# A change to a kernel

A Trainium2 kernel in raw Bass for eight cores. Each change is traced through the code before it is run; then its result is given, and at the end why.

## The inputs

From the reference program:

~~~python
D_MODEL = 1024
BATCH = 8
SEQ = 2048
DEPTH = 2
DEC_BATCH = 128
DEC_SEQ = 4
PAST_LEN = 16384
HEAD_DIM = 64
N_HEADS = D_MODEL // 128
N_KV_HEADS = 2
Q_GROUP = N_HEADS // N_KV_HEADS
WINDOW = 128
ATTN_WIDTH = N_HEADS * HEAD_DIM
KV_WIDTH = N_KV_HEADS * HEAD_DIM
SSM_WIDTH = D_MODEL // 2
GROUP_CH = 16
SSM_GROUPS = SSM_WIDTH // GROUP_CH
SSM_STATE = 64
D_FF = 4 * D_MODEL
IN_COLS = ATTN_WIDTH + 2 * KV_WIDTH + SSM_WIDTH + 2 * D_MODEL
EPS = 1e-6
DT_MIN = 0.001
DT_MAX = 0.1
NEG_INF = -1e30
def setup_inputs(seed: int = 0) -> dict:
    key = jax.random.key(seed)
    ks = jax.random.split(key, 32)
    f32 = jnp.float32
    nrm = lambda k, shape, s: jax.random.normal(k, shape, f32) * s
    rows = min(WINDOW, PAST_LEN)
    L, G, P, GC = DEPTH, SSM_GROUPS, SSM_STATE, GROUP_CH
    n_idx = jnp.arange(P, dtype=f32)
    return {
        'x_prompt': nrm(ks[0], (BATCH, SEQ, D_MODEL), 1.0),
        'x_sample': nrm(ks[1], (DEC_BATCH, DEC_SEQ, D_MODEL), 1.0),
        'cache_k': nrm(ks[2], (L, DEC_BATCH, rows, N_KV_HEADS, HEAD_DIM), 1.0),
        'cache_v': nrm(ks[3], (L, DEC_BATCH, rows, N_KV_HEADS, HEAD_DIM), 1.0),
        'state_ssm_re': nrm(ks[4], (L, DEC_BATCH, G, P), 0.5),
        'state_ssm_im': nrm(ks[5], (L, DEC_BATCH, G, P), 0.5),
        'norm1_g': 1.0 + nrm(ks[6], (L, D_MODEL), 0.02),
        'w_in': nrm(ks[7], (L, D_MODEL, IN_COLS), D_MODEL ** -0.5),
        'b_gate': nrm(ks[8], (L, 2 * D_MODEL), 0.01),
        'q_norm_g': 1.0 + nrm(ks[9], (L, HEAD_DIM), 0.02),
        'k_norm_g': 1.0 + nrm(ks[10], (L, HEAD_DIM), 0.02),
        'attn_sinks': nrm(ks[11], (L, N_HEADS), 0.5),
        'lam_re': -0.5 + nrm(ks[12], (L, G, P), 0.01),
        'lam_im': math.pi * n_idx + nrm(ks[13], (L, G, P), 0.01),
        'log_step': jax.random.uniform(ks[14], (L, G), f32, math.log(DT_MIN), math.log(DT_MAX)),
        'b_re': nrm(ks[15], (L, G, P, GC), (2 * GC) ** -0.5),
        'b_im': nrm(ks[16], (L, G, P, GC), (2 * GC) ** -0.5),
        'c_re': nrm(ks[17], (L, G, GC, P), P ** -0.5),
        'c_im': nrm(ks[18], (L, G, GC, P), P ** -0.5),
        'd_skip': nrm(ks[19], (L, SSM_WIDTH), 1.0),
        'w_glu': nrm(ks[20], (L, SSM_WIDTH, SSM_WIDTH), SSM_WIDTH ** -0.5),
        'b_glu': nrm(ks[21], (L, SSM_WIDTH), 0.01),
        'w_attn_o': nrm(ks[22], (L, ATTN_WIDTH, D_MODEL), ATTN_WIDTH ** -0.5),
        'w_ssm_o': nrm(ks[23], (L, SSM_WIDTH, D_MODEL), SSM_WIDTH ** -0.5),
        'w_out': nrm(ks[24], (L, D_MODEL, D_MODEL), D_MODEL ** -0.5),
        'norm2_g': 1.0 + nrm(ks[25], (L, D_MODEL), 0.02),
        'w_up': nrm(ks[26], (L, D_MODEL, D_FF), D_MODEL ** -0.5),
        'w_down': nrm(ks[27], (L, D_FF, D_MODEL), D_FF ** -0.5),
    }
~~~

## The kernel

This version passes the check below. Parts that the changes do not touch are left out, as marked.

~~~python
# ... lines 1 to 3 stand in the diff
import concourse.bass as bass
import concourse.mybir as mybir
from concourse.bass_utils import run_bass_kernel_spmd
F32 = mybir.dt.float32
BF16 = mybir.dt.bfloat16
I32 = mybir.dt.int32
AF = mybir.ActivationFunctionType
ALU = mybir.AluOpType
NCORES = 8
# ... lines 13 to 16 left out
L = 2
# ... lines 18 to 23 left out
P_G1, P_G2, P_BG, P_QKG, P_ESK, P_ESX, P_DSK, P_BGL, P_END = 0, 16, 32, 64, 68, 76, 84, 116, 124
# ... lines 25 to 30 left out
A_OFF = {}
# ... lines 32 to 38 left out
    def up(self, name, n=1):
        self.v[name] = self.v.get(name, 0) + n
        return self.v[name]
    def at(self, name):
        return self.v.get(name, 0)
# ... lines 44 to 47 left out
    def wait_ge(self, sem, value):
        if value > self.had.get(id(sem), 0):
            self.had[id(sem)] = value
            self.engine.wait_ge(sem, value)
def bc_mid(ap2, n):
    return ap2.unsqueeze(1).to_broadcast([ap2.shape[0], n, ap2.shape[1]])
def bc_last(ap2, n):
    return ap2.unsqueeze(2).to_broadcast([ap2.shape[0], ap2.shape[1], n])
def subs_of(b):
    return [(0, 512)] if b < 3 else [(0, 256), (256, 320)]
def width_of(b):
    return 512 if b < 3 else 576
FSUBS = [(0, 0, 512), (1, 512, 512), (2, 1024, 512), (3, 1536, 288), (3, 1824, 288)]
FUNITS = [(c, s) for c in range(8) for s in range(5)]
# ... lines 62 to 64 left out
def chunk_of(kind, i):
    if kind in ("ga", "gs", "out", "u", "q"):
        return kind + str(i // 2)
# ... lines 68 to 81 stand in the diff
        units = qk_units(b)
        for x, unit in enumerate(units):
# ... lines 84 to 103 left out
        yield from tiles(b, "so", range(4))
        for i in range(4, 8):
# ... lines 106 to 117 stand in the diff
            for m in range(8):
                yield ("dn", x - 1, m)
def make_plan():
    num, loads, last = {}, [], []
    count = 0
    for l in range(L):
        mine = {}
        def use(key, load):
            if key not in mine:
                mine[key] = len(loads)
# ... lines 128 to 134 stand in the diff
            if name is not None:
                use((b, name), ("a", l, b, name) + CHUNK[name])
# ... lines 137 to 143 stand in the diff
            if kind != "n2":
                c = FUNITS[x][0]
# ... lines 146 to 148 left out
NUM, LOADS, LAST = make_plan()
# ... lines 150 to 164 left out
        for kind, idx in (("gs", range(4)), ("glu", range(4)), ("so", range(4))):
# ... lines 166 to 177 left out
def sum_banks(blk):
    return ([6], [7], [5], [5, 4])[blk]
def build_program():
    nc = bass.Bass("TRN2", target_bir_lowering=False)
    def din(name, shape, dt=F32):
        return nc.dram_tensor(name, list(shape), dt, kind="ExternalInput").ap()
    def dout(name, shape, dt=F32):
        return nc.dram_tensor(name, list(shape), dt, kind="ExternalOutput").ap()
# ... lines 186 to 193 left out
    tab_p = din("tab_p", [L, 128, 48])
    tab_b = din("tab_b", [L, 128, 1024])
    tab_c = din("tab_c", [L, 128, 1024])
# ... lines 197 to 212 left out
    with stack:
# ... lines 214 to 217 left out
        PSUM = stack.enter_context(nc.psum_tensor("PS", [128, 8, 512], F32))
        X = sb("X", [128, 8, NT])
        WR = [sb("wr%d" % i, [128, 2048], BF16) for i in range(RING)]
        BM = sb("BM", [128, 2, 16, 128], BF16)
        CM = sb("CM", [128, 2, 16, 128], BF16)
        TM = sb("TM", [128, 16, 128], BF16)
# ... lines 224 to 227 left out
        ident = sb("ident", [128, 128])
# ... lines 229 to 232 left out
        MAGT = sb("MAGT", [128, 16, 128])
        H = sb("H", [128, 2, 8, 130], BF16)
        HM = sb("HM", [128, 2, 16])
# ... lines 236 to 238 left out
        TS = sb("TS", [128, 26, 16])
        TKI = sb("TKI", [128, 32], I32)
        XNS = [sb("XN%d" % i, [128, 8, 512 + 64 * i], BF16) for i in range(2)]
        SQ = [sb("SQ%d" % i, [128, 576], BF16) for i in range(2)]
        RS = sb("RS", [128, 576])
        def scope(prefix, shapes):
            st = ExitStack()
            out = {}
            for name, (shape, dt) in shapes.items():
                out[name] = st.enter_context(nc.sbuf_tensor(prefix + name, list(shape), dt))
            return st, out
# ... lines 250 to 253 left out
        sc2, A2 = scope("a_", dict(
            GA=([128, 8, 576], BF16), PT=([128, 2, 1152], BF16), Xc0=([128, 2, 512], BF16), Xc1=([128, 2, 512], BF16),
# ... lines 256 to 267 stand in the diff
        GA, PT, Ma, Mb = (A2[k] for k in ("GA", "PT", "Ma", "Mb"))
# ... lines 269 to 287 left out
# ... lines 288 to 296 stand in the diff
# ... lines 297 to 301 left out
        x0_in = [sem("x0_in%d" % i) for i in range(4)]
        tabx_in = sem("tabx_in")
        eb_made = sem("eb_made")
        blk_in = sem("blk_in")
        x_in = [sem("x_in%d" % i) for i in range(4)]
        tab_in = sem("tab_in")
        tab_step = sem("tab_step")
        tab_act = sem("tab_act")
        ph_step = sem("ph_step")
        bx_turned = sem("bx_turned")
        bm_out = sem("bm_out")
        k_lag = sem("k_lag")
        set_up = sem("set_up")
        pool_up = sem("pool_up")
        w_in = [sem("w_in%d" % i) for i in range(RING)]
        mm_done = sem("mm_done")
# ... lines 318 to 374 left out
        relu_done = sem("relu_done")
        hf_done = sem("hf_done")
        acc_done = sem("acc_done")
# ... lines 378 to 381 left out
        def fence(e, n):
            e.drain().then_inc(fence_in, 1)
            e.wait_ge(fence_in, FENCED * n.up("fence"))
# ... lines 385 to 388 left out
        tab_mark = {}
        def sp_program(sp):
# ... lines 391 to 398 left out
            for i in range(4):
                sp.wait_ge(x0_in[i], 16)
            def keep(names):
                for name in names:
                    li = sorted(KEPT)[n.up("kept") - 1]
# ... lines 404 to 409 stand in the diff
                    w.wait_ge(yg_in, n.at("yg_in"))
                    w.wait_ge(yg_in2, n.at("yg_in"))
                for i in range(2):
                    for d in range(4):
                        sp.dma_start(out=UP[32 * d:32 * d + 32, i::4, 0:128],
                                     in_=u_home(b)[32 * i:32 * i + 32, :, 128 * d:128 * d + 128]).then_inc(up_in, 16)
                        if b == 3:
# ... lines 417 to 434 stand in the diff
# ... lines 435 to 462 left out
                    if b == 3:
                        w.wait_ge(hs_step, 8 * (l + 1))
                        sp.dma_start(out=hs[l], in_=HS_flat).then_inc(hs_out, 16)
                        w.wait_ge(hc_step, tab_mark["hc", l])
                        sp.dma_start(out=hp[l].rearrange("p (c s) -> p c s", c=2), in_=HC[:, :, :]).then_inc(hp_out, 16)
# ... lines 468 to 477 stand in the diff
# ... lines 478 to 485 left out
        def pe_program(pe):
            n, w = Count(), Waiter(pe)
            occ = {}
            def claim(bank):
                if bank in occ:
                    w.wait_ge(*occ[bank])
# ... lines 492 to 501 left out
            def square_sums(piece, subs, banks):
                w.wait_ge(sq_done, n.up("sq"))
                for bank, (o, wd) in zip(banks, subs):
                    if piece == 0:
                        claim(bank)
                    mm = pe.matmul(PSUM[:, bank, 0:wd], lhsT=oned[:, :], rhs=SQ[piece % 2][:, o:o + wd], start=(piece == 0), stop=(piece == 7))
                mm.then_inc(mm_done, 1)
                n.up("mm")
# ... lines 510 to 534 stand in the diff
                    w.wait_ge(up_in2, n.at("up"))
                claim(6)
                claim(7)
                for i in range(4):
                    s = 4 * gi + i
                    pe.matmul(PSUM[:, 6, i * 128:(i + 1) * 128], lhsT=BM[:, 0, s, :], rhs=UP[:, s, 0:128], start=True, stop=True)
                    mm = pe.matmul(PSUM[:, 7, i * 128:(i + 1) * 128], lhsT=BM[:, 1, s, :], rhs=UP[:, s, 0:128], start=True, stop=True)
                mm.then_inc(x_done, 1)
                occ[6] = occ[7] = (xev_done, n.up("xev"))
# ... lines 544 to 586 left out
            def values(h):
                hp_ = h % 2
                bank = 4 + hp_
                w.wait_ge(eb_done, n.up("eb"))
                w.wait_ge(v_out, n.at("v"))
                claim(bank)
                out, Pt = PSUM[:, bank, :], PT[:, hp_, 0:1024].rearrange("p (t c) -> p t c", t=4)
                for t in (0, 2, 1):
                    pe.matmul(out[:, 128 * t:128 * t + 256], lhsT=VTO[:, 1 + t, hp_, :], rhs=Pt[:, t, :], start=(t == 0), stop=False)
                pe.matmul(out[:, 384:512], lhsT=VTO[:, 4, hp_, :], rhs=Pt[:, 3, 0:128], start=False, stop=False)
                pe.matmul(out[:, 0:128], lhsT=VTO[:, 0, hp_, :], rhs=Pt[:, 3, 128:256], start=False, stop=True).then_inc(pv_done, 1)
# ... lines 598 to 644 left out
            def block(l, b):
                subs, ns, units = subs_of(b), len(subs_of(b)), qk_units(b)
                XN = XNS[b % 2]
# ... lines 648 to 657 left out
                for x, (kind, i, si) in enumerate(units):
# ... lines 659 to 666 left out
                    if x:
# ... lines 668 to 673 stand in the diff
                    for k in range(8):
                        mm = pe.matmul(PSUM[:, bank, t * 128:(t + 1) * 128], lhsT=XN[:, k, 128 * t:128 * t + 128], rhs=Wkv[:, k, 128:256],
                                       start=(k == 0), stop=(k == 7))
                mm.then_inc(mm_done, 1)
                n.up("mm")
                occ[bank] = (v_out, n.up("v"))
                if b == 3:
                    bank = UNIT_BANKS[(len(units) + 1) % 4]
                    claim(bank)
# ... lines 683 to 690 stand in the diff
# ... lines 691 to 778 left out
            def ffn(l):
# ... lines 780 to 787 left out
                for x in range(len(FUNITS) + 1):
                    if x < len(FUNITS):
# ... lines 790 to 793 left out
                        if c == 0 and s < 4:
# ... lines 795 to 803 stand in the diff
                        c, s = FUNITS[x - 1]
                        blk, o, wd = FSUBS[s]
                        if s == 0:
                            W["dn", c] = [weights(4), weights(4)]
# ... lines 808 to 822 stand in the diff
                    square_sums(piece, subs_of(1), sum_banks(1))
                for b in range(4):
                    block(l, b)
# ... lines 826 to 834 stand in the diff
                return act.activation(out=out, in_=in_, func=AF.Copy)
            def sq_piece(number, blk, piece):
                c0, wd = 512 * blk, width_of(blk)
                w.wait_ge(mm_done, n.at("sums%d" % (piece % 2)))
                act.activation(out=SQ[piece % 2][:, 0:wd], in_=X[:, piece, c0:c0 + wd], func=AF.Square).then_inc(sq_done, 1)
                n.v["sums%d" % (piece % 2)] = number
            def rs(num7, subs, banks):
                w.wait_ge(mm_done, num7)
                w.wait_ge(xn_done, 8 * n.at("norms"))
                for bank, (o, wd) in zip(banks, subs):
                    act.activation(out=RS[:, o:o + wd], in_=PSUM[:, bank, 0:wd], func=AF.Ln, bias=EPS).then_inc(rs_ln, 1)
                for si, (o, wd) in enumerate(subs):
                    w.wait_ge(rs_ln, n.up("rs_ln"))
                    act.activation(out=RS[:, o:o + wd], in_=RS[:, o:o + wd], func=AF.Exp, scale=-0.5).then_inc(rs_done, 1)
                n.up("norms")
            def tables_first(l):
                w.wait_ge(tab_in, 16 * (l + 1))
                act.activation(out=TS[:, 2, :], in_=TS[:, 2, :], func=AF.Exp).then_inc(tab_act, 1)
            def tables_trig(l):
                w.wait_ge(tab_step, tab_mark["T1", l])
# ... lines 855 to 866 stand in the diff
                        w.wait_ge(mm_done, NUM[l, b, "u", i, si])
# ... lines 868 to 873 left out
            def states(g, gi):
                w.wait_ge(x_done, n.up("x"))
                if gi >= 2:
                    w.wait_ge(h_done, 4 * g + gi - 1)
                elif g > 0:
                    w.wait_ge(h_done, 4 * g)
                copy(Xc[gi % 2][:, :, :], PSUM[:, 6:8, :]).then_inc(xev_done, 1)
            def block(l, b):
# ... lines 882 to 904 left out
                for x in range(len(units)):
                    square(x)
                    if x:
# ... lines 908 to 913 stand in the diff
# ... lines 914 to 917 left out
                if b == 3:
                    if l > 0:
                        w.wait_ge(vf_out, 32 * l)
                    copy(VF[:, 0:128], vv[:, 3, :]).then_inc(vf_done, 1)
                copy(VTO[:, 1:5, 1, 64:128], vv[:, :, 64:128]).then_inc(v_out, 1)
                if b == 3:
                    vb = UNIT_BANKS[(len(units) + 1) % 4]
                    w.wait_ge(mm_done, num("vs", 0))
# ... lines 926 to 933 stand in the diff
# ... lines 934 to 1028 left out
            def ffn(l):
# ... lines 1030 to 1034 left out
                for x, (c, s) in enumerate(FUNITS):
# ... lines 1036 to 1038 left out
                    for j in range(4):
                        i = n.up("up")
# ... lines 1041 to 1047 stand in the diff
            act.wait_ge(par_in, 32)
            act.activation(out=par[:, P_ESK:P_DSK], in_=par[:, P_ESK:P_DSK], func=AF.Exp).then_inc(eb_made, 1)
            act.wait_ge(bias_in, 32)
# ... lines 1051 to 1071 stand in the diff
                    act.wait_ge(biasp_in, 16)
                    act.activation(out=EB[:, :, :].rearrange("p h c -> p (h c)"), in_=BIASP, func=AF.Exp).then_inc(eb_made, 1)
                    w.wait_ge(eb_made, 4)
                for b in range(4):
                    if l == 0 and b < 2:
                        w.wait_ge(x_in[b + 2], 16)
# ... lines 1078 to 1085 stand in the diff
                return dve.tensor_tensor(out=out, in0=a, in1=b, op=o)
            def stt(out, a, s, b, o0, o1):
                return dve.scalar_tensor_tensor(out=out, in0=a, scalar=s, in1=b, op0=o0, op1=o1)
            def norm(dst, blk, gcol, tiles=range(8)):
                c0, wd = 512 * blk, width_of(blk)
                if tiles[0] == 0:
                    w.wait_ge(rs_done, n.up("rs", len(subs_of(blk))))
                for k in tiles:
                    stt(dst(k), X[:, k, c0:c0 + wd], par[:, gcol + k:gcol + k + 1], RS[:, 0:wd], ALU.mult, ALU.mult).then_inc(xn_done, 1)
            def then(inst, mark=None):
                x = n.up("tab")
                inst.then_inc(tab_step, 1)
                if mark is not None:
                    tab_mark[mark] = x
                dve.wait_ge(tab_step, x)
# ... lines 1101 to 1104 left out
            def C_(out, a, mark=None):
                then(dve.tensor_copy(out=out, in_=a), mark)
# ... lines 1107 to 1115 left out
            def tables_angles(l):
# ... lines 1117 to 1125 left out
                S_(M1, ANG, math.pi, ALU.is_gt)
# ... lines 1127 to 1132 stand in the diff
                T_(T2_, SN, CS, ALU.mult)
# ... lines 1134 to 1160 left out
                T_(T1_, AP[1, 1], LR, ALU.mult)
# ... lines 1162 to 1189 stand in the diff
                    Ar, Ai = bc_last(AP[0, k], 32), bc_last(AP[1, k], 32)
# ... lines 1191 to 1201 stand in the diff
                for d0 in range(4):
                    for k in range(4 - d0):
                        d1 = d0 + k
# ... lines 1205 to 1210 stand in the diff
                j = n.up("qk")
# ... lines 1212 to 1342 left out
            def step(l, b, gi, m=1):
                if (l, b, gi) not in run:
                    run[l, b, gi] = ssm_pieces(4 * l + b, gi)
                for _ in range(m):
                    next(run[l, b, gi], None)
            def block(l, b):
                g = 4 * l + b
# ... lines 1350 to 1360 stand in the diff
                    for x in range(len(units)):
# ... lines 1362 to 1478 left out
            def ffn(l):
                def norm2(blk):
# ... lines 1481 to 1486 stand in the diff
                    blk, o, wd = FSUBS[s]
                    if c == 0 and s < 2:
                        norm2(s + 2)
                    for m in range(8):
                        i = n.up("dn")
                        w.wait_ge(mm_done, NUM[l, 9, "dn", x, m])
                        xv = X[:, m, o:o + wd]
# ... lines 1494 to 1499 stand in the diff
            dve.wait_ge(par_in, 32)
            for l in range(L):
                c = P_QKG + 2 * l
# ... lines 1503 to 1523 stand in the diff
                while n.at("load") < min(upto, len(LOADS)):
# ... lines 1525 to 1556 left out
            def phases(l):
                P4c, P4s = TS[:, 24, :], TS[:, 25, :]
                def then(inst):
                    x = n.up("ph")
                    inst.then_inc(ph_step, 1)
                    pool.wait_ge(ph_step, x)
                def T_(out, a, b, o):
                    then(pool.tensor_tensor(out=out, in0=a, in1=b, op=o))
                w.wait_ge(tab_step, tab_mark["P4", l])
                then(pool.tensor_copy(out=PHc32[:, :, 0], in_=P4c))
                then(pool.tensor_copy(out=PHs32[:, :, 0], in_=P4s))
                m = 1
                while m < 128:
                    for lo in range(0, m, 32):
                        k = min(32, m - lo)
# ... lines 1572 to 1589 stand in the diff
# ... lines 1590 to 1624 left out
            def ffn(l):
                base = PLACE["up", l, 0, 0]
                load(base + 6)
                for x, (c, s) in enumerate(FUNITS):
                    blk, o, wd = FSUBS[s]
                    if x >= 2:
                        w.wait_ge(mm_done, NUM[l, 9, "dn", x - 2, 7])
                    for j in range(4):
                        i = n.up("up")
# ... lines 1634 to 1639 stand in the diff
                        load(base + 4 * (c - 1) + 10)
                    if l < L - 1 and 8 <= x < 8 + len(A_CHUNKS):
                        name, k, cols = A_CHUNKS[x - 8]
                        part = slice(A_OFF[name], A_OFF[name] + k * cols)
                        pool.dma_start(out=wab[l + 1][:, part], in_=wa[l + 1][:, part]).then_inc(wab_cast, 16)
# ... lines 1645 to 1663 stand in the diff
# ... lines 1664 to 1672 left out
    ident = np.eye(128, dtype=np.float32)
    blk = np.zeros((128, 128), np.float32)
# ... lines 1675 to 1703 left out
    return dict(c_ident=ident, c_blk64=blk, c_biasp=biasp.reshape(128, 2048), c_biasc=biasc, c_biasnf=biasnf)
# ... lines 1705 to 1716 left out
        part = dict(u=m[:, 768:1280], kv=m[:, 512:768], q=m[:, 0:512][:, qperm], ga=m[:, 1280:2304], gs=m[:, 2304:3328],
                    ao=w_ao[l][qperm], glu=w_glu[l], so=w_so[l], out=w_out[l])
# ... lines 1719 to 1743 left out
    sp = lambda a: a.reshape(16, 128).T
    tab_p = np.zeros((L, 128, 48), np.float32)
    tab_b = np.zeros((L, 128, 2, 16, 2, 16), np.float32)
    tab_c = np.zeros((L, 128, 2, 16, 2, 16), np.float32)
# ... lines 1748 to 1762 left out
    states = [f(inp['state_ssm_re']).reshape(L, 128, 16, 128), f(inp['state_ssm_im']).reshape(L, 128, 16, 128)]
# ... lines 1764 to 1805 left out
~~~

## The check

Each version is built for the chip and then run in the instruction-level simulator with its race detector on. The run must end, and the outputs must be finite and agree with the reference within bounds. A version can fail by a data race, a semaphore race, a deadlock, NaN or inf, wrong values, a read of memory that it has not written, or a refusal by the build. The simulator fills memory that was never written with NaN and refuses most reads of bytes that still belong to an earlier tile.

## Change 1, to the kernel above

~~~diff
--- before.py
+++ after.py
@@ -1,3 +1,4 @@
+import itertools
 import math
 import numpy as np
 from contextlib import ExitStack
@@ -68,14 +69,15 @@
     if kind in ("ao", "so"):
         return kind + str(i // 4)
     return {"k": "kv", "v": "kv", "vs": "kv", "glu": "glu"}.get(kind)
-def mixing_items():
+def mixing_items(l):
     def tiles(b, kind, idx):
         for i in idx:
             for si in range(len(subs_of(b))):
                 yield (b, kind, i, si)
     for b in (0, 1):
-        for piece in range(8):
-            yield (b, "ss", piece, 0)
+        if b == 1 or l == 0:
+            for piece in range(8):
+                yield (b, "ss", piece, 0)
         if b == 0:
             yield from tiles(0, "u", range(4))
     for b in range(4):
@@ -106,12 +108,15 @@
             yield from tiles(b, "gs", [i])
             yield from tiles(b, "so", [i])
     yield from tiles(3, "out", range(8))
-def ffn_items():
+NEXT_SUMS = (37, 38)
+def ffn_items(l):
     yield ("n2", 0, 0)
     for x in range(len(FUNITS) + 1):
         if x < len(FUNITS):
             for j in range(4):
                 yield ("up", x, j)
+                if l < L - 1 and x in NEXT_SUMS:
+                    yield ("ss", 4 * (x - NEXT_SUMS[0]) + j, 0)
             if x < 3:
                 yield ("n2", x + 1, 0)
         if x >= 1:
@@ -128,7 +133,7 @@
                 loads.append(load)
                 last.append(0)
             last[mine[key]] = count
-        for b, kind, i, si in mixing_items():
+        for b, kind, i, si in mixing_items(l):
             count += 1
             num[l, b, kind, i, si] = count
             name = chunk_of(kind, i)
@@ -137,7 +142,11 @@
             if kind == "sav":
                 use((b, "ck"), ("cache", l, 0, "ck", 1, 2048))
                 use((b, "cv"), ("cache", l, 1, "cv", 1, 2048))
-        for kind, x, j in ffn_items():
+        for kind, x, j in ffn_items(l):
+            if kind == "ss":
+                count += 1
+                num[l + 1, 0, "ss", x, 0] = count
+                continue
             for piece in range(8 if kind == "n2" else 1):
                 count += 1
                 num[l, 9, kind, x, piece if kind == "n2" else j] = count
@@ -256,12 +265,12 @@
             Ma=([128, 2, 512], BF16), Mb=([128, 2, 512], BF16), Y10=([128, 512], BF16), Y11=([128, 512], BF16),
             T10=([128, 512], BF16), T11=([128, 512], BF16)))
         sc2.close()
-        sc2, TB = scope("t_", dict(BX=([128, 2, 16, 128], F32), Bi=([128, 2, 512], F32), Ci=([128, 2, 512], F32)))
+        sc2, TB = scope("t_", dict(BX0=([128, 16, 128], F32), BX1=([128, 16, 128], F32), Bi=([128, 2, 512], F32), Ci=([128, 2, 512], F32)))
         sc2.close()
         sc.close()
         sc, B = scope("b_", dict(
             XN2=([128, 8, 1600], BF16), H0=([128, 4, 512], BF16), H1=([128, 4, 512], BF16), R0=([128, 512], BF16),
-            R1=([128, 512], BF16)))
+            R1=([128, 512], BF16), BX0=([128, 16, 128], F32), Bi=([128, 2, 512], F32)))
         sc.close()
         UY, R2, KT, VTO, VS, UP = (A1[k] for k in ("UY", "R2", "KT", "VTO", "VS", "UP"))
         RSq = [A1["RSq0"], A1["RSq1"]]
@@ -288,9 +297,16 @@
         SA, SBt = ma_f[:, 0:256], ma_f[:, 256:512]
         PHc32 = CM[:, :, :, :].rearrange("p a s j -> p (a s j)").bitcast(F32).rearrange("p (s j) -> p s j", s=16)
         PHs32 = xn_flat[1][:, 0:4096].bitcast(F32).rearrange("p (s j) -> p s j", s=16)
-        PQ = UP[:, :, :].rearrange("p s j -> p (s j)")[:, 0:2048].bitcast(F32).rearrange("p (t s j) -> p t s j", t=2, s=16)
         r2_flat = R2[:, :, :].rearrange("p a b -> p (a b)")
-        TQ1, TQ2 = r2_flat[:, 0:1024].bitcast(F32), r2_flat[:, 1024:2048].bitcast(F32)
+        up_flat = UP[:, :, :].rearrange("p s j -> p (s j)").bitcast(F32)
+        h_flat = H[:, :, :, :].rearrange("p a s j -> p (a s j)").bitcast(F32)
+        bm_flat = BM[:, :, :, :].rearrange("p a s j -> p (a s j)").bitcast(F32)
+        PQ = [f[:, 0:1024].rearrange("p (t s j) -> p t s j", t=2, s=16) for f in (up_flat, h_flat)]
+        TQ1 = [r2_flat[:, 0:1024].bitcast(F32), bm_flat[:, 0:512]]
+        TQ2 = [r2_flat[:, 1024:2048].bitcast(F32), bm_flat[:, 512:1024]]
+        CI_IN = [TB["Ci"], bm_flat[:, 1024:2048].rearrange("p (c n) -> p c n", c=2)]
+        BI_IN = [TB["Bi"], B["Bi"]]
+        BXS = [[TB["BX0"], TB["BX1"]], [B["BX0"], MAGT]]
         def u_home(b):
             return UY if b == 0 else R2
         BIASP = MAGT[:, :, :].rearrange("p s j -> p (s j)")
@@ -404,6 +420,9 @@
                     assert LOADS[li][3] == name
                     w.wait_ge(w_in[li % RING], 16 * (li // RING + 1))
                     sp.dma_start(out=wab[0][:, A_OFF[name]:A_OFF[name] + 2048], in_=WR[li % RING][:, :]).then_inc(wab_out[li % RING], 16)
+            def table_inputs(l):
+                sp.dma_start(out=BI_IN[l][:, :, :], in_=tab_b[l].rearrange("p (c n) -> p c n", c=2)).then_inc(tabx_in, 16)
+                sp.dma_start(out=CI_IN[l][:, :, :], in_=tab_c[l].rearrange("p (c n) -> p c n", c=2)).then_inc(tabx_in, 16)
             def turn_u(b):
                 w.wait_ge(u_out, n.up("u", 4 * len(subs_of(b))))
                 if b > 0:
@@ -417,18 +436,16 @@
                             sp.dma_start(out=UP[32 * d:32 * d + 32, i::4, 128:144],
                                          in_=u_home(b)[32 * i:32 * i + 32, :, 512 + 16 * d:528 + 16 * d]).then_inc(up_in, 16)
             for l in range(L):
-                if l > 0:
-                    sp.dma_start(out=TS[:, 0:3, :], in_=tab_p[l].rearrange("p (a s) -> p a s", a=3)).then_inc(tab_in, 16)
-                sp.dma_start(out=TB["Bi"][:], in_=tab_b[l].rearrange("p (c n) -> p c n", c=2)).then_inc(tabx_in, 16)
-                sp.dma_start(out=TB["Ci"][:], in_=tab_c[l].rearrange("p (c n) -> p c n", c=2)).then_inc(tabx_in, 16)
                 if l == 0:
+                    table_inputs(0)
                     for b in range(1, 4):
                         c0, wd = b * 512, width_of(b)
                         sp.dma_start(out=X[:, :, c0:c0 + wd], in_=xt[:, :, c0:c0 + wd]).then_inc(x_in[b], 16)
                         if b == 1:
                             sp.dma_start(out=BIASP, in_=c_biasp[:, :]).then_inc(biasp_in, 16)
                     keep(("u0", "u1", "kv", "q0", "q1"))
-                w.wait_ge(ph_step, tab_mark["ph", l])
+                if l == 0:
+                    w.wait_ge(ph_step, tab_mark["ph", l])
                 turn_u(0)
                 for b in range(4):
                     g = 4 * l + b
@@ -468,10 +485,11 @@
                         w.wait_ge(hs_out, 16 * (l + 1))
                         w.wait_ge(hp_out, 16 * (l + 1))
                 fence(sp, n)
+                if l < L - 1:
+                    sp.dma_start(out=TS[:, 0:3, :], in_=tab_p[l + 1].rearrange("p (a s) -> p a s", a=3)).then_inc(tab_in, 16)
+                    table_inputs(l + 1)
                 sp.dma_start(out=kso[l], in_=cache_k[l][:, 4:128, :]).then_inc(shift_out, 16)
                 sp.dma_start(out=vso[l], in_=cache_v[l][:, 4:128, :]).then_inc(shift_out, 16)
-                if l < L - 1:
-                    fence(sp, n)
             for s, (blk, o, wd) in enumerate(FSUBS):
                 sp.wait_ge(acc_done, 8 * (len(FUNITS) * L - 5 + s + 1))
                 sp.dma_start(out=yt[:, :, o:o + wd], in_=X[:, :, o:o + wd]).then_inc(y_out, 16)
@@ -510,25 +528,25 @@
                 if piece == 7:
                     for bank in banks[:len(subs)]:
                         occ[bank] = (rs_ln, n.up("rs_ln"))
-            def tables(l):
-                BX, Ci = TB["BX"], TB["Ci"]
+            def turn_bx(l, c, gi):
                 w.wait_ge(tab_step, tab_mark["BX", l])
-                for c in range(2):
-                    for gi in range(4):
-                        bank = 7 - (4 * c + gi) % 2
-                        claim(bank)
-                        for i in range(4):
-                            tr = pe.transpose(out=PSUM[:, bank, i * 128:(i + 1) * 128], in_=BX[:, c, 4 * gi + i, :], identity=ident[:, :])
-                        tr.then_inc(bx_turned, 1)
-                        occ[bank] = (bm_out, n.up("bm"))
+                bank = 7 - (4 * c + gi) % 2
+                claim(bank)
+                for i in range(4):
+                    tr = pe.transpose(out=PSUM[:, bank, i * 128:(i + 1) * 128], in_=BXS[l][c][:, 4 * gi + i, :], identity=ident[:, :])
+                tr.then_inc(bx_turned, 1)
+                occ[bank] = (bm_out, n.up("bm"))
+            def lag_table(l, part):
                 w.wait_ge(tab_step, tab_mark["nCi", l])
-                claim(7)
-                for s in range(16):
+                if part == 0:
+                    claim(7)
+                for s in range(8 * part, 8 * part + 8):
                     for c in range(2):
-                        mm = pe.matmul(PSUM[:, 7, 32 * s:32 * s + 32], lhsT=BX[:, c, s, :], rhs=Ci[:, c, 32 * s:32 * s + 32],
+                        mm = pe.matmul(PSUM[:, 7, 32 * s:32 * s + 32], lhsT=BXS[l][c][:, s, :], rhs=CI_IN[l][:, c, 32 * s:32 * s + 32],
                                        start=(c == 0), stop=(c == 1))
-                mm.then_inc(k_lag, 1)
-                occ[7] = (tab_step, tab_mark["TM", l])
+                if part == 1:
+                    mm.then_inc(k_lag, 1)
+                    occ[7] = (tab_step, tab_mark["TM", l])
             def ssm_x(b, gi):
                 if gi == 0:
                     w.wait_ge(up_in, n.up("up", 128 * (2 if b == 3 else 1)))
@@ -668,6 +686,8 @@
                         stat(x - 1)
                     if x == 1 and b > 0:
                         ssm_x(b, 1)
+                    if b == 0 and l > 0 and x in (1, 4):
+                        ssm_x(b, x // 4)
                 bank = UNIT_BANKS[len(units) % 4]
                 claim(bank)
                 for t in range(4):
@@ -683,8 +703,12 @@
                     group(PSUM[0:64, bank, 0:128], [(XN[:, k, 512:576], Wkv[:, k, 128:256]) for k in range(8)])
                     occ[bank] = (v_out, n.up("v"))
                 stat(len(units) - 1)
-                if b == 0:
-                    tables(l)
+                if b == 0 and l == 0:
+                    for c in range(2):
+                        for gi in range(4):
+                            turn_bx(l, c, gi)
+                    lag_table(l, 0)
+                    lag_table(l, 1)
                     ssm_x(b, 0)
                     ssm_x(b, 1)
                 Wo = None
@@ -795,9 +819,11 @@
                             w.wait_ge(xn_done, 8 * n.up("norms"))
                         for j in range(4):
                             i = n.up("up_mm")
-                            if i > 3:
-                                w.wait_ge(relu_done, i - 3)
+                            claim(i % 3)
                             group(PSUM[:, i % 3, 0:wd], [(cols(W["up", c][j // 2], j, k, 2), x2(blk, k, o, wd)) for k in range(8)])
+                            occ[i % 3] = (relu_done, i)
+                            if l < L - 1 and x in NEXT_SUMS:
+                                square_sums(4 * (x - NEXT_SUMS[0]) + j, subs_of(0), sum_banks(0))
                         if c == 0 and s < 3:
                             norm2(s + 1)
                     if x >= 1:
@@ -808,15 +834,21 @@
                         w.wait_ge(hf_done, 4 * n.up("hf"))
                         for m in range(8):
                             i = n.up("dn_mm")
-                            if i > 3:
-                                w.wait_ge(acc_done, i - 3)
+                            claim(3 + i % 3)
                             group(PSUM[:, 3 + i % 3, 0:wd], [(cols(W["dn", c][m // 4], m, j, 4), Hf[(x - 1) % 2][:, j, 0:wd]) for j in range(4)])
+                            occ[3 + i % 3] = (acc_done, i)
+                    if l < L - 1 and x in (25, 26):
+                        lag_table(l + 1, x - 25)
+                    if l < L - 1 and 29 <= x < 33:
+                        for k in range(2 * (x - 29), 2 * (x - 29) + 2):
+                            turn_bx(l + 1, k // 4, k % 4)
             w.wait_ge(set_up, 3)
             w.wait_ge(blk_in, 16)
             w.wait_ge(par_in, 32)
             for l in range(L):
-                for piece in range(8):
-                    square_sums(piece, subs_of(0), sum_banks(0))
+                if l == 0:
+                    for piece in range(8):
+                        square_sums(piece, subs_of(0), sum_banks(0))
                 for _ in project_u(0):
                     pass
                 for piece in range(8):
@@ -826,9 +858,6 @@
                 fence(pe, n)
                 occ.clear()
                 ffn(l)
-                assert n.at("mm") == max(v for k, v in NUM.items() if k[0] == l)
-                if l < L - 1:
-                    fence(pe, n)
         def act_program(act):
             n, w = Count(), Waiter(act)
             def copy(out, in_):
@@ -855,12 +884,9 @@
                 act.activation(out=TS[:, 3, :], in_=TS[:, 4, :], func=AF.Exp).then_inc(tab_act, 1)
                 w.wait_ge(tab_step, tab_mark["ANG", l])
                 act.activation(out=TS[:, 10:12, :], in_=TS[:, 6:8, :], func=AF.Sin).then_inc(tab_act, 1)
-            def tables_bm(l):
-                for c in range(2):
-                    for gi in range(4):
-                        x = n.up("bx")
-                        w.wait_ge(bx_turned, x)
-                        copy(BM[:, c, 4 * gi:4 * gi + 4, :], PSUM[:, 7 - (4 * c + gi) % 2, :].rearrange("p (s j) -> p s j", s=4)).then_inc(bm_out, 1)
+            def tables_bm(c, gi):
+                w.wait_ge(bx_turned, n.up("bx"))
+                copy(BM[:, c, 4 * gi:4 * gi + 4, :], PSUM[:, 7 - (4 * c + gi) % 2, :].rearrange("p (s j) -> p s j", s=4)).then_inc(bm_out, 1)
             def u_copies(l, b):
                 for i in range(4):
                     for si, (o, wd) in enumerate(subs_of(b)):
@@ -908,6 +934,8 @@
                         root(x - 1)
                     if x == 1 and b > 0:
                         states(g, 1)
+                    if b == 0 and l > 0 and x in (1, 4):
+                        states(g, x // 4)
                 w.wait_ge(mm_done, num("v", 0))
                 vb = UNIT_BANKS[len(units) % 4]
                 vv = PSUM[:, vb, :].rearrange("p (t c) -> p t c", t=4)
@@ -926,8 +954,10 @@
                     copy(VF[0:64, 128:256], PSUM[0:64, vb, 0:128]).then_inc(vf_done, 1)
                     copy(VS[:, :], PSUM[0:64, vb, 0:128]).then_inc(v_out, 1)
                 root(len(units) - 1)
-                if b == 0:
-                    tables_bm(l)
+                if b == 0 and l == 0:
+                    for c in range(2):
+                        for gi in range(4):
+                            tables_bm(c, gi)
                     states(g, 0)
                     states(g, 1)
                 def exps(h):
@@ -1041,7 +1071,25 @@
                         w.wait_ge(mm_done, NUM[l, 9, "up", x, j])
                         if i > 2:
                             w.wait_ge(hf_done, i - 2)
+                        if l < L - 1 and (x, j) == (NEXT_SUMS[0], 0):
+                            w.wait_ge(acc_done, 8 * 36)
+                            for piece in range(2):
+                                sq_piece(NUM[l + 1, 0, "ss", piece, 0], 0, piece)
                         act.activation(out=B["R%d" % (j % 2)][:, 0:wd], in_=PSUM[:, i % 3, 0:wd], func=AF.Relu).then_inc(relu_done, 1)
+                        if l < L - 1 and x in NEXT_SUMS:
+                            piece = 4 * (x - NEXT_SUMS[0]) + j + 2
+                            if piece < 8:
+                                sq_piece(NUM[l + 1, 0, "ss", piece, 0], 0, piece)
+                    if l < L - 1:
+                        if x == 3:
+                            tables_first(l + 1)
+                        if x == 6:
+                            tables_trig(l + 1)
+                        if 30 <= x < 34:
+                            for k in range(2 * (x - 30), 2 * (x - 30) + 2):
+                                tables_bm(k // 4, k % 4)
+                        if x == NEXT_SUMS[1]:
+                            rs(NUM[l + 1, 0, "ss", 7, 0], subs_of(0), sum_banks(0))
                     if c == 0 and s < 3:
                         squares(s + 1, range(2, 8))
                         rs(NUM[l, 9, "n2", s + 1, 7], subs_of(s + 1), [6, 7])
@@ -1051,21 +1099,21 @@
             act.activation(out=EBc[:], in_=BIASC, func=AF.Exp).then_inc(eb_made, 1)
             act.activation(out=EBn[:], in_=BIASN, func=AF.Exp).then_inc(eb_made, 1)
             for l in range(L):
-                tables_first(l)
-                for i in range(4):
-                    if l == 0 and i % 2 == 0:
-                        w.wait_ge(x0_in[i // 2], 16)
-                    sq_piece(NUM[l, 0, "ss", i, 0], 0, i)
-                tables_trig(l)
-                for i in range(4, 8):
-                    if l == 0 and i % 2 == 0:
-                        w.wait_ge(x0_in[i // 2], 16)
-                    sq_piece(NUM[l, 0, "ss", i, 0], 0, i)
-                rs(NUM[l, 0, "ss", 7, 0], subs_of(0), sum_banks(0))
+                if l == 0:
+                    tables_first(l)
+                    for i in range(8):
+                        if i % 2 == 0:
+                            w.wait_ge(x0_in[i // 2], 16)
+                        sq_piece(NUM[l, 0, "ss", i, 0], 0, i)
+                        if i == 3:
+                            tables_trig(l)
+                    rs(NUM[l, 0, "ss", 7, 0], subs_of(0), sum_banks(0))
                 for _ in u_copies(l, 0):
                     pass
                 if l == 0:
                     w.wait_ge(x_in[1], 16)
+                else:
+                    w.wait_ge(acc_done, 8 * len(FUNITS) * l)
                 for i in range(8):
                     sq_piece(NUM[l, 1, "ss", i, 0], 1, i)
                 if l == 0:
@@ -1078,8 +1126,6 @@
                     block(l, b)
                 fence(act, n)
                 ffn(l)
-                if l < L - 1:
-                    fence(act, n)
         def dve_program(dve):
             n, w = Count(), Waiter(dve)
             def tt(out, a, b, o):
@@ -1127,6 +1173,7 @@
                 then(stt(ANG, M1, -TWO_PI, ANG, ALU.mult, ALU.add))
                 S_(M1, ANG, -math.pi, ALU.is_lt)
                 then(stt(ANG, M1, TWO_PI, ANG, ALU.mult, ALU.add), ("ANG", l))
+                yield
                 w.wait_ge(tab_act, 3 * l + 3)
                 T_(P4c, CS, CS, ALU.mult)
                 T_(P4s, SN, SN, ALU.mult)
@@ -1162,28 +1209,32 @@
                 T_(T2_, T3_, LI, ALU.mult)
                 T_(T1_, T1_, T2_, ALU.subtract)
                 T_(CI, T1_, TS[:, 8, :], ALU.mult)
+                yield
             def sv(ap2):
                 return ap2.rearrange("p (s c) -> p s c", s=16)
-            q1, q2 = sv(TQ1[:, 0:512]), sv(TQ2[:, 0:512])
             def tables_b(l):
-                BX, Bi, Ci = TB["BX"], TB["Bi"], TB["Ci"]
+                BX, Bi = BXS[l], BI_IN[l]
+                q1, q2 = sv(TQ1[l]), sv(TQ2[l])
                 w.wait_ge(tabx_in, 32 * (l + 1))
                 Br, Bm = sv(Bi[:, 0, :]), sv(Bi[:, 1, :])
-                bx = lambda c, d: BX[:, c, :, 32 * d:32 * d + 32]
+                bx = lambda c, d: BX[c][:, :, 32 * d:32 * d + 32]
                 CRb, CIb = bc_last(CR, 32), bc_last(CI, 32)
                 def cmul(outr, outi, ar, ai, br, bi, mark=None):
                     T_(q1, ar, br, ALU.mult)
                     T_(q2, ai, bi, ALU.mult)
                     T_(outr, q1, q2, ALU.subtract)
+                    yield
                     T_(q1, ar, bi, ALU.mult)
                     T_(q2, ai, br, ALU.mult)
                     T_(outi, q1, q2, ALU.add, mark)
-                cmul(bx(0, 3), bx(1, 3), Br, Bm, CRb, CIb)
+                    yield
+                yield from cmul(bx(0, 3), bx(1, 3), Br, Bm, CRb, CIb)
                 for k in range(1, 4):
-                    cmul(bx(0, 3 - k), bx(1, 3 - k), bx(0, 3), bx(1, 3), bc_last(AP[0, k], 32), bc_last(AP[1, k], 32),
-                         ("BX", l) if k == 3 else None)
+                    yield from cmul(bx(0, 3 - k), bx(1, 3 - k), bx(0, 3), bx(1, 3), bc_last(AP[0, k], 32), bc_last(AP[1, k], 32),
+                                    ("BX", l) if k == 3 else None)
             def tables_c(l):
-                Ci = TB["Ci"]
+                Ci = CI_IN[l]
+                q1, q2 = sv(TQ1[l]), sv(TQ2[l])
                 Cr, Cm = sv(Ci[:, 0, :]), sv(Ci[:, 1, :])
                 w.wait_ge(ph_step, tab_mark["ph", l])
                 for k in range(1, 5):
@@ -1191,11 +1242,14 @@
                     T_(q1, Cr, Ar, ALU.mult)
                     T_(q2, Cm, Ai, ALU.mult)
                     T_(CM[:, 0, :, 32 * (k - 1):32 * k], q1, q2, ALU.subtract)
+                    yield
                     T_(q1, Cr, Ai, ALU.mult)
                     T_(q2, Cm, Ar, ALU.mult)
                     then(stt(CM[:, 1, :, 32 * (k - 1):32 * k], q1, -1.0, q2, ALU.mult, ALU.subtract))
+                    yield
                 S_(Ci[:, 1, :], Ci[:, 1, :], -1.0, ALU.mult, ("nCi", l))
                 then(dve.memset(HC[:, :, :], 0.0))
+                yield
             def tables_t(l):
                 w.wait_ge(k_lag, l + 1)
                 kl = PSUM[:, 7, :].rearrange("p (s c) -> p s c", s=16)
@@ -1205,6 +1259,13 @@
                         q_ = 3 - k
                         C_(TM[32 * d0:32 * d0 + 32, :, 32 * d1:32 * d1 + 32], kl[32 * q_:32 * q_ + 32, :, :],
                            ("TM", l) if (d0, k) == (3, 0) else None)
+                    if d0 == 0 and k == 3:
+                        yield
+                yield
+            def tables_magt():
+                C_(MAGT[:, :, :], bc_last(MAG4, 128))
+                then(dve.memset(MAGT[:, :, 0:1], 0.0))
+                then(dve.memset(HM[:, :, :], 0.0))
             def qk_norm(l, b, x):
                 kind, i, si = qk_units(b)[x]
                 o, wd = subs_of(b)[si]
@@ -1350,11 +1411,17 @@
                 subs, ns, units = subs_of(b), len(subs_of(b)), qk_units(b)
                 num = lambda kind, i, si=0: NUM[l, b, kind, i, si]
                 n.up("up", 128 * (2 if b == 3 else 1))
-                if b == 0:
+                if b == 0 and l == 0:
                     for x in range(len(units)):
                         qk_norm(l, b, x)
-                    tables_t(l)
+                    for _ in tables_t(l):
+                        pass
                     step(l, b, 0, 7)
+                elif b == 0:
+                    for x in range(len(units)):
+                        qk_norm(l, b, x)
+                        if x >= 2:
+                            step(l, b, 0, (2, 2, 3)[x - 2])
                 else:
                     step(l, b, 0)
                     left = [(0, 2), (1, 1), (1, 1), (1, 1), (1, 1)]
@@ -1481,6 +1548,31 @@
                     c0, wd = 512 * blk, width_of(blk)
                     dst = (lambda k: XNS[0][:, k, 0:512]) if blk == 0 else (lambda k: B["XN2"][:, k, c0 - 512:c0 - 512 + wd])
                     norm(dst, blk, P_G2 + 8 * l)
+                def next_tables(l, x):
+                    if x == 4:
+                        work["angles"] = tables_angles(l)
+                        next(work["angles"])
+                    if x == 6:
+                        next(work["angles"])
+                    if x == 7:
+                        work["b"] = tables_b(l)
+                    if 7 <= x < 15:
+                        next(work["b"])
+                    if x == 19:
+                        work["c"] = tables_c(l)
+                    if 19 <= x < 23:
+                        next(work["c"])
+                        next(work["c"])
+                    if x == 23:
+                        next(work["c"])
+                    if x == 26:
+                        work["t"] = tables_t(l)
+                    if x in (26, 27):
+                        next(work["t"])
+                    if x == 34:
+                        w.wait_ge(bx_turned, 8 * (l + 1))
+                        tables_magt()
+                work = {}
                 norm2(0)
                 norm2(1)
                 for x, (c, s) in enumerate(FUNITS):
@@ -1494,6 +1586,11 @@
                         if c > 0:
                             w.wait_ge(acc_done, i - 40)
                         tt(xv, xv, PSUM[:, 3 + i % 3, 0:wd], ALU.add).then_inc(acc_done, 1)
+                    if l < L - 1:
+                        next_tables(l + 1, x)
+                        if x == NEXT_SUMS[0]:
+                            w.wait_ge(acc_done, 8 * 36)
+                            norm(lambda k: XNS[0][:, k, 0:512], 0, P_G1 + 8 * (l + 1))
             dve.memset(ones[:], 1.0).then_inc(set_up, 1)
             dve.memset(oned[:], 1.0 / D).then_inc(set_up, 1)
             dve.memset(TM[:], 0.0).then_inc(set_up, 1)
@@ -1503,21 +1600,21 @@
                 dve.tensor_scalar(out=par[:, c:c + 1], in0=par[:, c:c + 1], scalar1=0.125, scalar2=None, op0=ALU.mult).then_inc(set_up, 1)
             w.wait_ge(set_up, 3 + L)
             for l in range(L):
-                tables_angles(l)
-                norm(lambda k: XNS[0][:, k, 0:512], 0, P_G1 + 8 * l)
-                tables_b(l)
-                tables_c(l)
-                w.wait_ge(ph_step, tab_mark["ph", l])
-                w.wait_ge(eb_made, 4)
-                C_(MAGT[:, :, :], bc_last(MAG4, 128))
-                then(dve.memset(MAGT[:, :, 0:1], 0.0))
-                then(dve.memset(HM[:, :, :], 0.0))
+                if l == 0:
+                    for _ in tables_angles(l):
+                        pass
+                    norm(lambda k: XNS[0][:, k, 0:512], 0, P_G1 + 8 * l)
+                    for _ in itertools.chain(tables_b(l), tables_c(l)):
+                        pass
+                    w.wait_ge(ph_step, tab_mark["ph", l])
+                    w.wait_ge(eb_made, 4)
+                    tables_magt()
+                else:
+                    w.wait_ge(acc_done, 8 * len(FUNITS) * l)
                 for b in range(4):
                     block(l, b)
                 fence(dve, n)
                 ffn(l)
-                if l < L - 1:
-                    fence(dve, n)
         def pool_program(pool):
             n, w = Count(), Waiter(pool)
             def load(upto):
@@ -1572,18 +1669,21 @@
                         a_c, a_s = PHc32[:, :, lo:lo + k], PHs32[:, :, lo:lo + k]
                         b_c = PHc32[:, :, m - 1:m].to_broadcast([128, 16, k])
                         b_s = PHs32[:, :, m - 1:m].to_broadcast([128, 16, k])
-                        p, q = PQ[:, 0, :, 0:k], PQ[:, 1, :, 0:k]
+                        p, q = PQ[l][:, 0, :, 0:k], PQ[l][:, 1, :, 0:k]
                         T_(p, a_c, b_c, ALU.mult)
                         T_(q, a_s, b_s, ALU.mult)
                         T_(PHc32[:, :, m + lo:m + lo + k], p, q, ALU.subtract)
                         T_(p, a_c, b_s, ALU.mult)
                         T_(q, a_s, b_c, ALU.mult)
                         T_(PHs32[:, :, m + lo:m + lo + k], p, q, ALU.add)
+                        yield
                     m *= 2
                 then(pool.tensor_copy(out=PH[:, 0, :, :], in_=PHc32))
+                yield
                 then(pool.tensor_copy(out=PH[:, 1, :, :], in_=PHs32))
                 then(pool.tensor_copy(out=P4c, in_=PHc32[:, :, 127]))
                 then(pool.tensor_copy(out=P4s, in_=PHs32[:, :, 127]))
+                yield
             def block(l, b):
                 g = 4 * l + b
                 ns = len(subs_of(b))
@@ -1634,6 +1734,10 @@
                         w.wait_ge(relu_done, i)
                         R = B["R%d" % (j % 2)]
                         pool.tensor_tensor(out=B["H%d" % (x % 2)][:, j, 0:wd], in0=R[:, 0:wd], in1=R[:, 0:wd], op=ALU.mult).then_inc(hf_done, 1)
+                    if l < L - 1 and x == 9:
+                        turned = phases(l + 1)
+                    if l < L - 1 and 9 <= x < 19:
+                        next(turned)
                     if s == 4:
                         load(base + 4 * c + 8)
                     if s == 0 and c > 0:
@@ -1645,19 +1749,21 @@
             load(6)
             pool.dma_start(out=blk64[:], in_=c_blk64[:, :]).then_inc(blk_in, 16)
             for l in range(L):
+                if l > 0:
+                    w.wait_ge(mm_done, NUM[l - 1, 9, "up", len(FUNITS) - 1, 3])
                 pool.memset(KT[:, 0:128], 0.0).then_inc(carried, 1)
                 pool.memset(VTO[:, 0, :, :], 0.0).then_inc(carried, 1)
                 pool.memset(VTO[:, 1:5, 0, 64:128], 1.0)
                 pool.memset(VTO[:, 1:5, 1, 0:64], 1.0).then_inc(pool_up, 1)
                 load_to(l, 0, "ga0")
-                phases(l)
+                if l == 0:
+                    for _ in phases(l):
+                        pass
                 turn_u(0)
                 for b in range(4):
                     block(l, b)
                 fence(pool, n)
                 ffn(l)
-                if l < L - 1:
-                    fence(pool, n)
         for l_ in range(L):
             tab_mark["ph", l_] = (l_ + 1) * (2 + 6 * 8 + 4)
         dve_program(nc.vector)
~~~

### Trace

1. The hunks in order.
 - `itertools` is imported.
 - `mixing_items(l)` drops block 0's "ss" items for l = 1. `ffn_items(l)` adds them after the up groups of x = 37 and 38. `make_plan` numbers them under l+1.
 - `TB["BX"]` becomes BX0/BX1. Scope B gains BX0 (8192 bytes) and Bi (4096 bytes). PQ, TQ1, TQ2, CI_IN, BI_IN and BXS become per layer, aliased for l = 1 on H, BM and MAGT.
 - SP: table loads move behind the mixing fence; the `ph_step` wait is kept only for l = 0; the fence after the FFN goes.
 - PE: `turn_bx` and `lag_table` (banks 6, 7) are split and called inside the FFN at x = 25, 26, 29..32; `ssm_x` moves to units 1 and 4; FFN bank waits become `claim`/`occ`.
 - ACT: tables, next sums and `rs` move into the FFN.
 - DVE: tables become generators driven by `next_tables`; the norm comes at x = 37; steps are interleaved.
 - Pool: `phases` becomes a generator at x = 9..18; the KT/VTO memsets wait on the last up.

2. Numbering. In the plan, x = 37 yields up j then ss j, and x = 38 yields up j then ss 4+j, followed by the dn items of x-1. PE issues `group(...)` and then `square_sums(4 * (x - NEXT_SUMS[0]) + j, ...)`, and dn afterwards, so the orders agree. The entry `num[l + 1, 0, "ss", x, 0]` carries the piece as x. `mixing_items(1)` does not overwrite it, because it yields block 0's "ss" only if `b == 1 or l == 0`. The `continue` skips `use`, which is right as the sums take no weights.

3. Generator counts.
 - Angles: two yields, advanced at x = 4 and 6.
 - `tables_b`: four cmuls of two yields make 8, for x = 7..14.
 - `tables_c`: 8 plus 1, against two each at 19..22 and one at 23.
 - `tables_t`: 2, for 26 and 27.
 - `phases`: m = 1..32 gives 6 trips and m = 64 gives two, so 8, plus 2 yields at the end: 10, for x = 9..18. The mark stays 2+48+4 = 54 per layer.
 None falls short and none raises StopIteration.

4. Who feeds the tables? After the fence SP loads TS (`tab_in` reaches 32), Bi and Ci (`tabx_in` reaches 64). ACT waits 16*2 in `tables_first` after x = 3. DVE starts angles at x = 4, ACT trig follows at x = 6 on mark ANG, and DVE resumes at x = 6 on `tab_act` 6. Pool waits for P4 at x = 9, and DVE waits for ph at x = 19. Each wait points to a step that needs no later FFN unit of the waiter.

5. Aliases for l = 1. BM is 2*16*128*2 = 8192 bytes, or 2048 floats: TQ1 0..511, TQ2 512..1023, Ci 1024..2047, disjoint. H is 2*8*130 bf16, or 1040 floats, and PQ needs 1024. Layer 0's reads of BM, H, CM, MAGT and XNS[1] lie before the mixing fence. Does BM get its final contents while Ci or TQ is still read? PE reads Ci in `lag_table` at x = 25, 26, after `nCi`, which follows every use of q1 and q2. ACT writes BM only after `bx_turned`, issued from x = 29 behind those matmuls; the Trainium skill's TensorE page has matmuls complete in program order. MAGT as BX1 is rewritten at x = 34 after `w.wait_ge(bx_turned, 8 * (l + 1))`, that is 16, also behind the lag matmuls. Closed.

6. Banks. Up uses 0..2, dn 3..5, lag 7, turns 7 and 6 alternately, sums 6. At x = 25 `claim(7)` waits for the `rs_ln` left by the n2 sums. Each 32-column lag group opens and closes before the next, so the bits cleared by a later start hurt no open group. After part 1 `occ[7]` is the TM mark, so the first turn at x = 29 waits until DVE has read bank 7 at x = 26, 27. Could that hang? DVE x = 27 needs dn 27, issued in PE trip 28; `k_lag` 2 is issued in trip 26. No cycle. Turn k = 7 goes to bank 6 with `bm_out` 16; ACT evacuates two per x = 30..33, and PE trips 31 and 32 need only counts from ACT's preceding trips. The sum at x = 37 claims bank 6 and waits for 16.

7. Is BM complete before `ssm_x` reads it? That last claim already held PE for `bm_out` 16, with ACT strict FIFO, so all eight copies are done. TM and CM precede the TM mark on which PE waited. Closed without a wait of their own.

8. Next sums. Before the first relu of x = 37 ACT waits `acc_done` 8*36 = 288, units 0..35. Unit 35 is block 0's last, and its dn is in PE trip 36, which needs only relus already made. Pieces 0 and 1 fill both SQ buffers. Piece 2 follows relu (37,0) and waits for sum 0, which PE issues after that up. Piece 7 follows relu (38,1) and needs sum 5, issued after up (38,1). `rs` follows x = 38. DVE waits for it after unit 37, whose dn comes after sum 7 in trip 38. Neither trip needs the waiting DVE for more than accumulations already done.

9. Does the new norm overwrite live data? It writes XNS[0], block 0's FFN input, last read by up of x = 35; DVE has by then taken unit 37's matmul count, later in PE order. RS is guarded by `xn_done` in `rs`. X columns 0..511 are final after unit 35, and DVE waits on its own 288.

10. The removed FFN fence. All five engines lose one, so `FENCED * n.up("fence")` stays balanced. Banks: `occ` now survives into mixing with `relu_done` and `acc_done` values, hence the `claim` rewrite. X for block 1: ACT and DVE wait 8*40 = 320. Scope A over B: a u matmul of layer 1 stands behind all PE reads of XN2, H0, H1 and BX0, and PE's dn 39 waited for `hf_done`, behind Pool's reads of R. ACT's UY writes, SP's UP writes behind `u_out`, and the q/k work are thus ordered.

11. Pool's KT and VTO memsets are weaker: they wait only for up (39,3). That covers XN2's 25600 bytes, but not PE's dn reads of H0 and H1. Are KT and VTO inside XN2's span? The A1 layout is left out. The visible members are small (VTO 2560 bytes, UP at least 4608), so an offset below 25600 is plausible though not shown. This stays a residual risk.

12. Block 0 of layer 1. Units number 5. PE and ACT do x/states 0 at x = 1 and 1 at x = 4; PE's second claim waits `xev_done` of the first, which ACT makes at its x = 1. `states` waits h_done 4*4 = 16, all from layer 0. DVE steps 2+2+3 = 7 as before, after qk_norm 2, 3, 4; the first follows ACT's copy. The dropped `ph_step` wait in SP guarded PQ in UP, and PQ now lies in H for l = 1.

13. HC is zeroed at x = 23, after SP's visible `hp_out` wait and the fence. Scope B grows from 35840 to 48128 bytes, beside A1 plus an A2 of about 26 KB; the total cannot be formed.

14. Weighing: no printed line gives a fault. The riskiest access is the KT/VTO memset after the removed fence, closed by the wait on up (39,3) if those tiles lie within XN2. The next is BM's reuse, closed by `bm_out` 16. The forecast is a pass, with a race in step 11 as the leading alternative.

Verdict before the run: it passes the check (chance of passing: 77 in 100).

### Result

The version failed with a data race.

~~~text
RaceCondition: Single-core race (core 0)
READ(a_VTO) without proper synchronization with prior op WRITE(a_VTO) which is Pool instruction #554, but this READ is only synchronized with Pool instructions through #553.
Prior Instruction I-8626 :  PL Memset out=[dt.bfloat16@a_VTO_set+320:[[1280, 128], [256, 4], [1, 64]]] mode=Const constant=16256 
Current Instruction I-16600 :  PE Matmult out=[dt.float32@PS_set+2048:[[4096, 128], [1, 256]]] in=[dt.bfloat16@a_PT_set:[[2304, 128], [1, 256]], dt.bfloat16@a_VTO_set+256:[[1280, 128], [1, 128]]] start_tensor_calc=True stop_tensor_calc=False tile_size=(128, 128) tile_position=(0, 0) 
~~~

## Trying a fix

The message says that PE #I-16600 reads `VTO` from element 256, `VTO[:, 1, 0, :]`, while ordered only through Pool #553. Pool #554 (I-8626) starts at element 320 = 256 + 64: it is `pool.memset(VTO[:, 1:5, 0, 64:128], 1.0)`, which carries no increment. The next memset's `pool_up` would cover it, but evidently nothing on PE's path waits for layer 1's. Before the change `phases(l)` followed these memsets, so the `ph_step` waits of DVE and SP ordered them indirectly. The change runs `phases(l + 1)` inside the FFN, before the memsets, and drops SP's layer 1 wait. PE must wait for `pool_up` of its own layer before the blocks. That also covers the sibling memset of `VTO[:, 1:5, 1, 0:64]`, `KT[:, 0:128]` and `VTO[:, 0, :, :]`.

~~~diff
--- before.py
+++ after.py
@@ -854,4 +854,5 @@
                 for piece in range(8):
                     square_sums(piece, subs_of(1), sum_banks(1))
+                w.wait_ge(pool_up, l + 1)
                 for b in range(4):
                     block(l, b)
~~~

The fourth memset's increment follows the other three in Pool order, so a PE wait for `l + 1` covers all four. The printed code raises `pool_up` once per layer; another increment in a left-out line would weaken the wait. Pool reaches the memsets without needing layer 1 work of PE, so no cycle appears. The main risk is a second access that leaned on the moved `phases` or the removed fence, later in layer 1. Chance of passing: 77 in 100.

The patched version passed the check.

The pass confirms the missing order. The run ended, so nothing that Pool does before the memsets, its left-out loads included, waits for PE work behind the new wait. That no left-out line touches `pool_up` is not shown; the try assumed it. The patched version was not run on a chip. The patch cures the fault, but the wait stands earlier than VTO's reads need: PE's q and k work also waits for the memsets. A wait in `values` before its matmuls would order the reported read as well, without holding that work.

## Why change 1 failed

The deciding rule is from the Trainium skill's architecture page: engines run in parallel and synchronize only through semaphores. Before the change PE's `tables(l)` waited for the `nCi` mark, which DVE reached only after `ph_step` had reached `tab_mark["ph", l]`. Whether a chip lacks this order too is not shown; if it does, a matmul could read bytes older than the memset, and ordinary timing may hide it.

The trace in hindsight. Step 12 stopped short at a true sentence: "The dropped `ph_step` wait in SP guarded PQ in UP". That was taken as its only job. With `phases(l)` after the memsets on Pool, the wait also ordered the memsets that Pool had issued before it. The printed waits of `values` are only on `eb_done` and `v_out`, besides `claim`.

Step 11 reached the right group of instructions but asked only whether the memsets overwrite data still being read by dn. It never asked who waits for their result, although `pool.memset(VTO[:, 1:5, 0, 64:128], 1.0)` visibly carries no increment. Its own suspicion is not the reported pair. The patched version keeps the same wait on up (39,3) and passed the detector, so no such race showed there; the chip is not settled by that.

Step 4 checked `ph_step` only as a feed for the tables. Step 14 was false where it called the KT/VTO memset "closed by the wait on up (39,3)": that wait guards only what the memset overwrites, and orders no later read of VTO behind it. Step 6 was false where it said that "PE trips 31 and 32 need only counts from ACT's preceding trips". PE turns units 2(x - 29) and the next in trip x, and each claim needs the copy two units earlier, which ACT makes in the same trip x. There is still no cycle, because that copy needs only the turns of PE's trip x - 1 and stands behind relus whose up groups PE issues before its turns. The sums recounted in steps 2, 3, 5, 8 and 13 hold.

To carry over. When a block that increments a semaphore is moved ahead of other writes on the same engine, list every earlier write that its increments used to publish, and find a new wait for each reader of those writes that nothing else orders behind them.
